# Fixed buffer units for four late expert down-weights, and the order of the layer-1 modulation and projection loads that follow

A Trainium2 kernel in raw Bass, reviewed for correctness before it was run.

## The reference

~~~python
import math
import jax, jax.numpy as jnp
from jax import lax
import numpy as np
D_MODEL = 1024
BATCH = 1
SEQ = 256
DEPTH = 2
A_HEAD_DIM = 64
A_HEADS = D_MODEL // A_HEAD_DIM
DILATED_PAIRS = ((128, 1), (512, 4), (2048, 16))
DBLK = 128
MLA_HEADS = D_MODEL // 64
Q_RANK = 3 * D_MODEL // 8
KV_RANK = D_MODEL // 4
NOPE_DIM = 64
ROPE_DIM = 32
QK_DIM = NOPE_DIM + ROPE_DIM
V_DIM = 64
QBLK = 128
ROPE_THETA = 10000.0
N_EXPERTS = 64
N_GROUPS = 8
TOPK_GROUPS = 4
TOP_K = 6
EXPERT_DIM = D_MODEL // 4
SHARED_DIM = D_MODEL // 4
ROUTED_SCALE = 2.5
EXPERT_BLOCK = 256
NORM_EPS = 1e-6
kernel_name = 'yoco_dilated_mla_moe_adaln_block'
def _layer_split():
    n_a = (DEPTH + 1) // 2
    return n_a, DEPTH - n_a
def rms_norm(x, g):
    x32 = x.astype(jnp.float32)
    y = x32 * lax.rsqrt(jnp.mean(x32 * x32, axis=-1, keepdims=True) + NORM_EPS)
    return (y * g.astype(jnp.float32)).astype(x.dtype)
def apply_rope(t, pos):
    half = t.shape[-1] // 2
    inv = jnp.power(ROPE_THETA, -jnp.arange(half, dtype=jnp.float32) / half)
    ang = pos.astype(jnp.float32)[..., None] * inv
    cos = jnp.cos(ang)[:, :, None, :]
    sin = jnp.sin(ang)[:, :, None, :]
    t1 = t[..., :half].astype(jnp.float32)
    t2 = t[..., half:].astype(jnp.float32)
    return jnp.concatenate([t1 * cos - t2 * sin, t1 * sin + t2 * cos], axis=-1).astype(t.dtype)
def alibi_slopes(n_heads):
    return jnp.exp2(-8.0 * jnp.arange(1, n_heads + 1, dtype=jnp.float32) / n_heads)
def dilated_branch(q, k, v, pos, slopes, dil, span):
    B, S, H, Dh = q.shape
    L = S // dil
    nb = -(-L // DBLK)
    Lp = nb * DBLK
    def residues(t):
        return jnp.swapaxes(t.reshape((B, L, dil) + t.shape[2:]), 1, 2)
    def pad_len(t, front, back):
        widths = [(0, 0)] * t.ndim
        widths[2] = (front, back)
        return jnp.pad(t, widths)
    def key_windows(t):
        t = pad_len(t, DBLK, Lp - L).reshape((B, dil, nb + 1, DBLK) + t.shape[3:])
        return jnp.concatenate([t[:, :, :-1], t[:, :, 1:]], axis=3)
    qb = pad_len(residues(q), 0, Lp - L).reshape(B, dil, nb, DBLK, H, Dh)
    kw = key_windows(residues(k))
    vw = key_windows(residues(v))
    pr = residues(pos)
    pq = pad_len(pr, 0, Lp - L).reshape(B, dil, nb, DBLK)
    pk = key_windows(pr)
    s = jnp.einsum('brnqhd,brnkhd->brnhqk', qb, kw,
                   preferred_element_type=jnp.float32) * (Dh ** -0.5)
    rel = (pq[..., :, None] - pk[..., None, :]).astype(jnp.float32)
    s = s - slopes[:, None, None] * rel[:, :, :, None]
    a_idx = jnp.arange(DBLK)[:, None]
    c_idx = jnp.arange(2 * DBLK)[None, :]
    dist = a_idx - c_idx + DBLK
    key_idx = jnp.arange(nb)[:, None, None] * DBLK + c_idx[None] - DBLK
    valid = (dist >= 0) & (dist <= span) & (key_idx >= 0)
    s = jnp.where(valid[:, None], s, -jnp.inf)
    m = jnp.max(s, axis=-1, keepdims=True)
    p = jnp.exp(s - m)
    l = jnp.sum(p, axis=-1)
    o = jnp.einsum('brnhqk,brnkhd->brnqhd', p.astype(v.dtype), vw,
                   preferred_element_type=jnp.float32)
    o = o / jnp.moveaxis(l, 3, 4)[..., None]
    lse = jnp.moveaxis(m[..., 0] + jnp.log(l), 3, 4)
    def back(t):
        rest = t.shape[4:]
        t = t.reshape((B, dil, Lp) + rest)[:, :, :L]
        return jnp.swapaxes(t, 1, 2).reshape((B, S) + rest)
    return back(o), back(lse)
def dilated_attention(h, pos, w_qkv, q_norm, k_norm, w_o):
    B, S, _ = h.shape
    qkv = (h @ w_qkv).reshape(B, S, 3, A_HEADS, A_HEAD_DIM)
    q = rms_norm(qkv[:, :, 0], q_norm)
    k = rms_norm(qkv[:, :, 1], k_norm)
    v = qkv[:, :, 2]
    slopes = alibi_slopes(A_HEADS)
    outs, lses = [], []
    for win, dil in DILATED_PAIRS:
        o_b, lse_b = dilated_branch(q, k, v, pos, slopes, dil, win // dil)
        outs.append(o_b)
        lses.append(lse_b)
    wts = jax.nn.softmax(jnp.stack(lses), axis=0)
    o = jnp.einsum('gbsh,gbshd->bshd', wts, jnp.stack(outs))
    return o.reshape(B, S, A_HEADS * A_HEAD_DIM).astype(h.dtype) @ w_o
def shared_kv(x, c, pos, kv_ada_w, kv_ada_b, kv_norm_g, kv_w_down, kv_latent_norm,
              kv_w_uk, kv_w_uv, kv_k_norm):
    B, S, _ = x.shape
    mod = jax.nn.silu(c) @ kv_ada_w + kv_ada_b
    shift, scale = jnp.split(mod, 2, axis=-1)
    h = rms_norm(x, kv_norm_g) * (1.0 + scale[:, None]) + shift[:, None]
    down = h @ kv_w_down
    c_kv = rms_norm(down[..., :KV_RANK], kv_latent_norm)
    k_pe = down[..., KV_RANK:]
    k_nope = (c_kv @ kv_w_uk).reshape(B, S, MLA_HEADS, NOPE_DIM)
    v = (c_kv @ kv_w_uv).reshape(B, S, MLA_HEADS, V_DIM)
    k = jnp.concatenate(
        [k_nope, jnp.broadcast_to(k_pe[:, :, None, :], (B, S, MLA_HEADS, ROPE_DIM))], axis=-1)
    k = rms_norm(k, kv_k_norm)
    k = jnp.concatenate([k[..., :NOPE_DIM], apply_rope(k[..., NOPE_DIM:], pos)], axis=-1)
    return k, v
def mla_attention(h, k, v, pos, w_dq, q_latent_norm, w_uq, q_norm, w_o):
    B, S, _ = h.shape
    c_q = rms_norm(h @ w_dq, q_latent_norm)
    q = (c_q @ w_uq).reshape(B, S, MLA_HEADS, QK_DIM)
    q = rms_norm(q, q_norm)
    q = jnp.concatenate([q[..., :NOPE_DIM], apply_rope(q[..., NOPE_DIM:], pos)], axis=-1)
    nq = S // QBLK
    qb = jnp.moveaxis(q.reshape(B, nq, QBLK, MLA_HEADS, QK_DIM), 1, 0)
    key_pos = jnp.arange(S)
    def block(args):
        qi, start = args
        s = jnp.einsum('bqhd,bkhd->bhqk', qi, k,
                       preferred_element_type=jnp.float32) * (QK_DIM ** -0.5)
        mask = (start + jnp.arange(QBLK))[:, None] >= key_pos[None, :]
        p = jax.nn.softmax(jnp.where(mask, s, -jnp.inf), axis=-1)
        return jnp.einsum('bhqk,bkhd->bqhd', p.astype(v.dtype), v)
    o = lax.map(block, (qb, jnp.arange(nq) * QBLK))
    o = jnp.moveaxis(o, 0, 1).reshape(B, S, MLA_HEADS * V_DIM)
    return o @ w_o
def swiglu(x, w_gu, w_dn):
    g, u = jnp.split(x @ w_gu, 2, axis=-1)
    return (jax.nn.silu(g) * u) @ w_dn
def routed_experts(xf, idx, wts, w_gu, w_dn):
    N, D = xf.shape
    E = w_gu.shape[0]
    K = idx.shape[1]
    A = N * K
    e = idx.reshape(-1)
    tok = jnp.repeat(jnp.arange(N, dtype=jnp.int32), K)
    w = wts.reshape(-1)
    order = jnp.argsort(e, stable=True)
    e_s, tok_s, w_s = e[order], tok[order], w[order]
    counts = jnp.bincount(e, length=E)
    padded = ((counts + EXPERT_BLOCK - 1) // EXPERT_BLOCK) * EXPERT_BLOCK
    pad_end = jnp.cumsum(padded)
    pad_start = pad_end - padded
    raw_start = jnp.cumsum(counts) - counts
    dest = pad_start[e_s] + jnp.arange(A) - raw_start[e_s]
    nblk = (A + E * (EXPERT_BLOCK - 1) + EXPERT_BLOCK - 1) // EXPERT_BLOCK
    P = nblk * EXPERT_BLOCK
    buf_tok = jnp.full((P,), N, dtype=jnp.int32).at[dest].set(tok_s)
    buf_w = jnp.zeros((P,), jnp.float32).at[dest].set(w_s.astype(jnp.float32))
    blk_e = jnp.minimum(
        jnp.searchsorted(pad_end, jnp.arange(nblk) * EXPERT_BLOCK, side='right'), E - 1)
    x_pad = jnp.concatenate([xf, jnp.zeros((1, D), xf.dtype)], axis=0)
    def step(acc, inp):
        t, wb, ei = inp
        y = swiglu(x_pad[t], w_gu[ei], w_dn[ei])
        return acc.at[t].add(y.astype(jnp.float32) * wb[:, None]), None
    acc, _ = lax.scan(step, jnp.zeros((N + 1, D), jnp.float32),
                      (buf_tok.reshape(nblk, EXPERT_BLOCK), buf_w.reshape(nblk, EXPERT_BLOCK), blk_e))
    return acc[:N].astype(xf.dtype)
def moe_ffn(h, w_router, router_bias, w_gate_up, w_down, shared_gate_up, shared_down):
    B, S, D = h.shape
    xf = h.reshape(-1, D)
    N = xf.shape[0]
    scores = jax.nn.sigmoid(jnp.einsum('nd,de->ne', xf, w_router,
                                       preferred_element_type=jnp.float32))
    sel = scores + router_bias.astype(jnp.float32)
    grp = sel.reshape(N, N_GROUPS, N_EXPERTS // N_GROUPS)
    gscore = jnp.sum(lax.top_k(grp, 2)[0], axis=-1)
    _, gidx = lax.top_k(gscore, TOPK_GROUPS)
    gmask = jnp.sum(jax.nn.one_hot(gidx, N_GROUPS), axis=1) > 0
    emask = jnp.repeat(gmask, N_EXPERTS // N_GROUPS, axis=1)
    _, idx = lax.top_k(jnp.where(emask, sel, -jnp.inf), TOP_K)
    w = jnp.take_along_axis(scores, idx, axis=1)
    w = w / jnp.sum(w, axis=-1, keepdims=True) * ROUTED_SCALE
    routed = routed_experts(xf, idx, w, w_gate_up, w_down)
    shared = swiglu(xf, shared_gate_up, shared_down)
    return (routed + shared).reshape(B, S, D)
def setup_inputs(seed: int = 0) -> dict:
    key = jax.random.key(seed)
    ks = jax.random.split(key, 40)
    ctr = [0]
    def nxt():
        ctr[0] += 1
        return ks[ctr[0] - 1]
    f32 = jnp.float32
    D = D_MODEL
    n_a, n_b = _layer_split()
    def w(shape, fan_in, scale=1.0):
        return jax.random.normal(nxt(), shape, f32) * (scale * fan_in ** -0.5)
    def gain(shape):
        return 1.0 + 0.05 * jax.random.normal(nxt(), shape, f32)
    def small(shape, s):
        return s * jax.random.normal(nxt(), shape, f32)
    x = jax.random.normal(nxt(), (BATCH, SEQ, D), f32)
    c = jax.random.normal(nxt(), (BATCH, D), f32)
    pos = (jnp.arange(SEQ, dtype=jnp.int32)[None, :]
           + jax.random.randint(nxt(), (BATCH, 1), 0, 64, dtype=jnp.int32))
    return {
        'x': x, 'c': c, 'pos': pos,
        'ada_w': w((DEPTH, D, 6 * D), D, 0.5),
        'ada_b': small((DEPTH, 6 * D), 0.05),
        'norm1_g': gain((DEPTH, D)),
        'norm2_g': gain((DEPTH, D)),
        'a_w_qkv': w((n_a, D, 3 * A_HEADS * A_HEAD_DIM), D),
        'a_q_norm': gain((n_a, A_HEAD_DIM)),
        'a_k_norm': gain((n_a, A_HEAD_DIM)),
        'a_w_o': w((n_a, A_HEADS * A_HEAD_DIM, D), A_HEADS * A_HEAD_DIM),
        'kv_ada_w': w((D, 2 * D), D, 0.5),
        'kv_ada_b': small((2 * D,), 0.05),
        'kv_norm_g': gain((D,)),
        'kv_w_down': w((D, KV_RANK + ROPE_DIM), D),
        'kv_latent_norm': gain((KV_RANK,)),
        'kv_w_uk': w((KV_RANK, MLA_HEADS * NOPE_DIM), KV_RANK),
        'kv_w_uv': w((KV_RANK, MLA_HEADS * V_DIM), KV_RANK),
        'kv_k_norm': gain((QK_DIM,)),
        'b_w_dq': w((n_b, D, Q_RANK), D),
        'b_q_latent_norm': gain((n_b, Q_RANK)),
        'b_w_uq': w((n_b, Q_RANK, MLA_HEADS * QK_DIM), Q_RANK),
        'b_q_norm': gain((n_b, QK_DIM)),
        'b_w_o': w((n_b, MLA_HEADS * V_DIM, D), MLA_HEADS * V_DIM),
        'moe_w_router': w((DEPTH, D, N_EXPERTS), D),
        'moe_router_bias': small((DEPTH, N_EXPERTS), 0.01),
        'moe_w_gate_up': w((DEPTH, N_EXPERTS, D, 2 * EXPERT_DIM), D),
        'moe_w_down': w((DEPTH, N_EXPERTS, EXPERT_DIM, D), EXPERT_DIM),
        'moe_shared_gate_up': w((DEPTH, D, 2 * SHARED_DIM), D),
        'moe_shared_down': w((DEPTH, SHARED_DIM, D), SHARED_DIM),
    }
def reference(x, c, pos, ada_w, ada_b, norm1_g, norm2_g, a_w_qkv, a_q_norm, a_k_norm, a_w_o,
              kv_ada_w, kv_ada_b, kv_norm_g, kv_w_down, kv_latent_norm, kv_w_uk, kv_w_uv,
              kv_k_norm, b_w_dq, b_q_latent_norm, b_w_uq, b_q_norm, b_w_o, moe_w_router,
              moe_router_bias, moe_w_gate_up, moe_w_down, moe_shared_gate_up, moe_shared_down):
    n_a, _ = _layer_split()
    cond = jax.nn.silu(c)
    k_sh = None
    v_sh = None
    for l in range(DEPTH):
        mod = cond @ ada_w[l] + ada_b[l]
        sh1, sc1, g1, sh2, sc2, g2 = [m[:, None, :] for m in jnp.split(mod, 6, axis=-1)]
        if l == n_a:
            k_sh, v_sh = shared_kv(x, c, pos, kv_ada_w, kv_ada_b, kv_norm_g, kv_w_down,
                                   kv_latent_norm, kv_w_uk, kv_w_uv, kv_k_norm)
        h = rms_norm(x, norm1_g[l]) * (1.0 + sc1) + sh1
        if l < n_a:
            y = dilated_attention(h, pos, a_w_qkv[l], a_q_norm[l], a_k_norm[l], a_w_o[l])
        else:
            j = l - n_a
            y = mla_attention(h, k_sh, v_sh, pos, b_w_dq[j], b_q_latent_norm[j], b_w_uq[j],
                              b_q_norm[j], b_w_o[j])
        x = x + g1 * y
        h = rms_norm(x, norm2_g[l]) * (1.0 + sc2) + sh2
        x = x + g2 * moe_ffn(h, moe_w_router[l], moe_router_bias[l], moe_w_gate_up[l],
                             moe_w_down[l], moe_shared_gate_up[l], moe_shared_down[l])
    return x
_drawn_inputs = setup_inputs
def setup_inputs(seed=0):
    import zlib
    import numpy as np
    out = dict(_drawn_inputs(seed))
    spreads = {}
    factors = {'kv_norm_g': 4.284,
     'kv_latent_norm': 3.358,
     'kv_k_norm': 5.584,
     'b_q_latent_norm': 4.97,
     'b_q_norm': 7.57}
    for name, (base, spread) in spreads.items():
        noise = np.random.default_rng([zlib.crc32(name.encode()), seed]).standard_normal(out[name].shape)
        drawn = base * np.exp(spread * noise) if base else spread * noise
        out[name] = __import__('jax').numpy.asarray(drawn.astype(out[name].dtype))
    for name, factor in factors.items():
        out[name] = (out[name] * factor).astype(out[name].dtype)
    return out
~~~

## The kernel before

This version passed the check below.

Parts that the change does not touch are left out, as marked.

~~~python
import itertools
from contextlib import ExitStack
import numpy as np
import concourse.bass as bass
from concourse import mybir
P = 128
F32 = mybir.dt.float32
F32R = mybir.dt.float32r
I32 = mybir.dt.int32
ALU = mybir.AluOpType
ACT = mybir.ActivationFunctionType
AX_X = mybir.AxisListType.X
N = 256
NT = N // P
D = 1024
KT = D // P
H = 16
HD = 64
QR = 384
KVR = 256
ROPE = 32
QK = HD + ROPE
QW = 4 * QK
E = 64
G = 8
TOPG = 4
TOPK = 6
FE = 256
ROUTED_SCALE = 2.5
THETA = 10000.0
EPS = 1e-6
C = 64
ADA = 4 * 512
FIXED = 5
OVER = 32
ITEMS = E + OVER
MASKED = -1e30
ORDER_PS, TABT_PS, PLACES, AT_PS, OVER_PS = 1, 2, 3, 4, 5
FLAGS_SB, TABT_SB, ONEHOT_SB = 1, 2, 3
PI = float(np.float32(3.1415925))
RING = 5
CH = 2048
SC = 3 * P
PASSES, PARTS, RANK_OF = [], [], []
def add_pass(*parts):
    tiles, groups, at = [], [], 0
    tile = min(C, *[width for _, width in parts])
    for rank, width in parts:
        position = len(RANK_OF)
        RANK_OF.append(rank)
        if groups and groups[-1][3] == width:
            groups[-1][2] += 1
        else:
            groups.append([at, position, 1, width])
        for s0 in range(0, width, tile):
            w = min(tile, width - s0)
            tiles.append((at, w, position, s0))
            at += w
    PASSES.append(tiles)
    PARTS.append(groups)
LAST_WIDE = FIXED + 17
def plan_passes():
    wide, narrow = itertools.count(FIXED + 1), itertools.count(LAST_WIDE + 1)
    add_pass((0, 64), (1, 64))
    add_pass((2, 64), (3, 64))
    add_pass((4, 64), (next(narrow), 32), (next(narrow), 32))
    for kind in "qqpqpqpqpxqpqpmpqpq":
        if kind == "q":
            add_pass(*[(next(narrow), 32) for _ in range(4)])
        elif kind == "p":
            add_pass(*[(next(wide), 64) for _ in range(2)])
        elif kind == "m":
            add_pass((next(wide), 64), (next(narrow), 32), (next(narrow), 32))
        else:
            add_pass((FIXED, 96), (E - 1, 32))
plan_passes()
NP = len(PASSES)
SHARED_UP, SHARED_DOWN, RESIDUAL = 4, 6, 17
WHOLE, WHOLE_FROM = 2, 5
def positions(p):
    return sorted({position for _, _, position, _ in PASSES[p]})
PASS_OF = {j: p for p in range(NP) for j in positions(p)}
def weight_items(p):
    js = positions(p)
    if WHOLE_FROM <= p < NP - 1:
        return [("gu", j, WHOLE) for j in js] + [("dn", j, 0) for j in js]
    return [("gu", j, half) for half in range(2) for j in js] + [("dn", j, 0) for j in js]
EARLY_UNITS = ((("dn", 2, 0), 8), (("gu", 1, 0), 9), (("gu", 0, 1), 0), (("gu", 1, 1), 1), (("gu", 2, 0), 2), (("gu", 3, 0), 3),
               (("dn", 0, 0), 10), (("dn", 1, 0), 11))
LATE_UNITS = ((("gu", 0, 0), 18), (("gu", 2, 1), 4), (("gu", 3, 1), 5), (("gu", 4, 0), 6), (("gu", 4, 1), 7))
LAST_UNITS = ((("dn", 3, 0), 12), (("dn", 4, 0), 14))
UNITS = 19
ROWS_UNIT, RING_UNIT = 18, 17
ROUTER_UNIT, HT_UNIT, SECOND_UNIT = 16, 13, 15
PAIRS = 7
SHARED = ("dn", "shared", 0)
def reading_order():
    turns = []
    for p in range(NP):
        if p == SHARED_UP:
            turns.append("shared_up")
        turns += [("gu", p, 0), ("gu", p, 1)]
        if p:
            turns += [("dn", p - 1)] if p == 1 else []
            turns.append(("dn", p))
        if p == SHARED_DOWN:
            turns.append("shared_down")
    return turns
def units_of(item, unit):
    u = unit[item]
    return (u, u + 1) if item[0] == "gu" and item[2] == WHOLE else (u,)
def assign_units():
    turn_of = {turn: i for i, turn in enumerate(reading_order())}
    def turn_read(item):
        kind, j, half = item
        if item == SHARED:
            return turn_of["shared_down"]
        return turn_of[("gu", PASS_OF[j], min(half, 1)) if kind == "gu" else ("dn", PASS_OF[j])]
    unit = dict(EARLY_UNITS + LATE_UNITS + LAST_UNITS)
    users = {u: [item] for item, u in unit.items()}
    signals = {u: [item] for item, u in unit.items()}
    free = {u: turn_read(item) for item, u in unit.items() if u != ROWS_UNIT}
    free.update({SECOND_UNIT: turn_of["shared_up"], HT_UNIT: turn_of["shared_up"], ROUTER_UNIT: -1, RING_UNIT: -1})
    loads = []
    for p in range(2, NP):
        loads.append([item for item in weight_items(p) if item not in unit] + ([SHARED] if p == SHARED_DOWN - 1 else []))
        for item in loads[-1]:
            if item[0] == "gu" and item[2] == WHOLE:
                u = min(range(0, 2 * PAIRS, 2), key=lambda u: (max(free[u], free[u + 1]), u))
            elif WHOLE_FROM <= p < NP - 1:
                u = min(free, key=lambda u: (free[u], u < 2 * PAIRS, u))
            else:
                u = min(free, key=lambda u: (free[u], u))
            unit[item] = u
            for v in units_of(item, unit):
                users.setdefault(v, []).append(item)
                free[v] = turn_read(item)
            signals.setdefault(u, []).append(item)
    return unit, users, signals, loads
UNIT, USERS, SIGNALS, LOADS = assign_units()
CO, _at = {}, 0
for _name, _n in (("ident", P), ("ones", P), ("quarters", 4), ("strips", 1), ("eps", 1), ("halfpi", 1),
                  ("tri", P), ("logcount", SC), ("causal", SC), ("slot1", 96), ("iota", OVER), ("inv", ROPE // 2), ("row", 1),
                  ("bonus_row", E), ("bonus_col", 1), ("rank_of", E)):
    CO[_name] = (_at, _at + _n)
    _at += _n
NCONST = _at
NCONST_A = CO["tri"][0]
VR, _at = {}, 0
for _name, _n in (("ada_b", 96), ("norm1_g", 16), ("norm2_g", 16), ("kv_ada_b", 16), ("kv_norm_g", 8),
                  ("b_q_latent_norm", 3), ("kv_latent_norm", 2), ("a_q_norm", 1),
                  ("a_k_norm", 1), ("b_q_norm", 1), ("kv_k_norm", 1)):
    VR[_name] = (_at, _at + _n)
    _at += _n
NROWS = _at
NROWS_B = NROWS - P
def constants():
    c = np.zeros((P, NCONST), np.float32)
    q = np.arange(P)[:, None]
    k = np.arange(P)[None, :]
    def put(name, value):
        c[:, CO[name][0]:CO[name][1]] = value
    put("ident", q == k)
    put("tri", q < k)
    put("ones", 1.0)
    dist = np.concatenate([q - k, q + P - k, q - k], axis=1)
    seen = (dist <= 128).astype(np.int64) + (dist % 4 == 0) + (dist % 16 == 0)
    put("logcount", np.where((dist >= 0) & (seen > 0), np.log(np.maximum(seen, 1)), MASKED))
    put("causal", np.where(dist >= 0, 0.0, MASKED))
    put("slot1", np.arange(1, 97)[None, :])
    first = lambda e: E - 1 - e + 32768 * np.maximum(FIXED - e, 0)
    put("bonus_row", first(np.arange(E))[None, :])
    put("bonus_col", np.where(q < E, first(q), 0))
# ... lines 174 to 182 left out
def build(nc: bass.Bass, t: dict, out: bass.AP):
    with ExitStack() as ctx:
        sems = {}
        def sem(name):
            if name not in sems:
                sems[name] = ctx.enter_context(nc.semaphore(name))
            return sems[name]
        def sb(name, shape, dt=F32, scope=ctx):
            return scope.enter_context(nc.sbuf_tensor(name, shape, dt))
        bank = [ctx.enter_context(nc.psum_tensor(f"bank{i}", [P, 512], F32)) for i in range(8)]
# ... lines 193 to 226 left out
        with ExitStack() as att:
# ... lines 228 to 250 left out
            with ExitStack() as second:
# ... lines 252 to 256 left out
                def in_kT(*shape):
                    n = int(np.prod(shape))
                    v = flat_kT[:, at[0]:at[0] + n]
                    at[0] += n
                    names = "abcd"[:len(shape)]
                    return v.rearrange(f"p ({' '.join(names)}) -> p {' '.join(names)}", **dict(zip(names, shape)))
                lat_kv = in_kT(NT, KVR)
# ... lines 264 to 321 left out
        def rows_loads():
            loads_a, loads_b = [], []
            for name in ("ada_b", "norm1_g", "norm2_g", "kv_ada_b", "kv_norm_g", "b_q_latent_norm", "kv_latent_norm"):
                r0, r1 = VR[name]
                src = t[name]
                if len(src.shape) == 2:
                    src = src.rearrange("l (k p) -> (l k) p", p=P)
                else:
# ... lines 330 to 332 left out
            for name, n, reps in (("a_q_norm", HD, 2), ("a_k_norm", HD, 2), ("b_q_norm", QK, 1), ("kv_k_norm", QK, 1)):
                src = t[name] if len(t[name].shape) == 2 else t[name].rearrange("(a n) -> a n", a=1)
                r = VR[name][0] - P
                for rep in range(reps):
                    loads_b.append((rows_b[r:r + 1, rep * n:rep * n + n], src))
            return loads_a, loads_b
        ROWS_A, ROWS_B = rows_loads()
# ... lines 340 to 348 left out
        ADA_IN_WO = (3, 5)
        ADA_TURN = {1: 4, 2: 5, 6: 6, 3: 7, 4: 8, 5: 9}
        AMP_TURN = {1: 5, 2: 7, 3: 8}
        SUMS_TURN = {1: 1, 2: 2, 3: 3, 4: 5, 5: 6}
        PART_SUMS = 4
        ROW_TURN = {1: 1, 2: 2, 6: 3, 3: 4, 4: 6, 5: 7}
        PART_ROW = 5
        GATES_BY = {1: 0, 2: 2, 6: 4, 4: 4, 3: 4, 5: 6}
        GATE_GROUP = (1, 2, 4, 5)
        for g in (1, 2, 6):
            ada_chunks(g, 0, KT)
        for l in range(2):
            if l == 1:
                kvd = by_rows(t["kv_w_down"])
                dq = by_rows(t["b_w_dq"][0])
                chunk(("dq", 1, 1), dq[:, KT // 2:KT, :], KT // 2, QR)
                chunk(("dq", 1, 0), dq[:, 0:KT // 2, :], KT // 2, QR)
                chunk(("uk", 1, 0), by_rows(t["kv_w_uk"]), 2, D)
                chunk(("kvd", 1, 1), kvd[:, KT // 2:KT, :], KT // 2, KVR + ROPE)
                chunk(("kvd", 1, 0), kvd[:, 0:KT // 2, :], KT // 2, KVR + ROPE)
                chunk(("uv", 1, 0), by_rows(t["kv_w_uv"]), 2, D)
            wo = by_rows(t["a_w_o"][0] if l == 0 else t["b_w_o"][0])
            sgu = by_rows(t["moe_shared_gate_up"][l])
            def wo_chunk(j):
                chunk(("wo", l, j), wo[:, :, j * 256:(j + 1) * 256], KT, 256)
            def sgu_chunk(j):
                chunk(("sgu", l, j), sgu[:, :, j * 256:(j + 1) * 256], KT, 256)
            g = ADA_IN_WO[l]
            ada_chunks(g, 0, 2)
            wo_chunk(0)
            ada_chunks(g, 2, 3)
            wo_chunk(1)
            if l == 0:
                ada_chunks(g, 3, 5)
                wo_chunk(2)
                ada_chunks(g, 5, 6)
                sgu_chunk(0)
                ada_chunks(g, 6, KT)
                sgu_chunk(1)
            else:
                ada_chunks(g, 3, 4)
                wo_chunk(2)
                ada_chunks(g, 4, KT)
                sgu_chunk(0)
                sgu_chunk(1)
        number = {c[0]: i for i, c in enumerate(chunks)}
        def ring_of(i):
            return (i + 4) % RING
        whole_at = [w.rearrange("p k n -> p (k n)") for w in w_gu_0 + w_gu_1]
        whole_at += [w_gu_x[:, :, :].rearrange("p h n -> p (h n)"), w_dn_both[:, :, :, :].rearrange("p u f d -> p (u f d)"),
                     xn_hT[:, :, :].rearrange("p h n -> p (h n)")]
        unit_at, xg = [], []
        for l in range(2):
            a, b = (ring_of(number[("sgu", l, j)]) for j in range(2))
            free = [r for r in range(RING) if r not in (a, b)]
            halves = [w[:, h * KT // 2:(h + 1) * KT // 2, :].rearrange("p k n -> p (k n)") for w in w_gu_0 + w_gu_1 for h in range(2)]
            unit_at.append(halves + [w_gu_x[:, h, :] for h in range(2)] + [w.rearrange("p f n -> p (f n)") for w in w_dn_0]
                           + [xn_hT[:, 0, :], xn_hT[:, 1, :], ring[:, a, :], ring[:, b, :],
                              gate_all[:, 0:2, :].rearrange("p a d -> p (a d)"), ring[:, free[0], :], w_gu_y[:, :]])
            xg.append([ring[:, r, :].rearrange("p (k c) -> p k c", k=KT) for r in free[1:]])
            if l == 0:
                xg_rings = free[1:]
                unit_of_ring = {free[0]: RING_UNIT, a: 14, b: SECOND_UNIT}
        ADA_4_UNIT = (13, 16, 9, 7, 11, 5, 6, 8)
        ADA_4_ON_PE = (1, 2, 0)
        ADA_4_PE, ADA_4_ACC = len(ADA_4_ON_PE), 4
        ada_4 = [unit_at[1][u] for u in ADA_4_UNIT]
        UQ_UNIT = (0, 1, 2, 10)
        uq_w = [unit_at[1][u][:, 0:3 * QW].rearrange("p (k n) -> p k n", k=3) for u in UQ_UNIT]
        def wait_between(eng, u):
            eng.wait_ge(sem(f"unit_in{u}"), 16 * (len(SIGNALS[u]) + 1))
        def gu_item(j, half):
            return ("gu", j, half) if ("gu", j, half) in UNIT else ("gu", j, WHOLE)
        def gu_half(l, j, half):
            item = gu_item(j, half)
            return unit_at[l][UNIT[item] + (half if item[2] == WHOLE else 0)].rearrange("p (k n) -> p k n", k=KT // 2)
        def down_of(l, item):
            return unit_at[l][UNIT[item]].rearrange("p (f n) -> p f n", f=FE // P)
        def wait_unit(eng, l, item):
            u = UNIT[item]
            eng.wait_ge(sem(f"unit_in{u}"), 16 * (l * (len(SIGNALS[u]) + (u in ADA_4_UNIT + UQ_UNIT)) + SIGNALS[u].index(item) + 1))
        def wait_read(eng, l, item):
            kind, j, half = item
            if item == SHARED:
                eng.wait_ge(sem("shared_done"), l + 1)
            elif kind == "gu":
                eng.wait_ge(sem(f"gu_done{l}"), 2 * PASS_OF[j] + 1 + min(half, 1))
            else:
                eng.wait_ge(sem(f"down_done{l}"), 2 * PASS_OF[j] + 2)
        def slot(name):
            i = number[name]
            _, _, k, n = chunks[i]
            return ring[:, ring_of(i), 0:k * n].rearrange("p (k n) -> p k n", k=k)
        def freed(eng, name):
            i = number[name]
            eng.wait_ge(sem(f"chunk_used{ring_of(i)}"), i // RING + 1)
        wo_last = xn[:, :, :].rearrange("p t d -> p (t d)").rearrange("p (k n) -> p k n", k=KT)
        squares = qT[:, 8:16, :].rearrange("p k n -> p (k n)").rearrange("p (i d) -> p i d", i=4)
        part_sums = small[:, 40:48].rearrange("p (t c) -> p t c", t=NT)
        def ring_pair(r):
            return ring[:, r:r + 2, :].rearrange("p a (k s n) -> p (a k) s n", s=2, n=N)
        def as_block(w):
            return w[:, :, :].rearrange("p a n -> p (a n)").rearrange("p (k s n) -> p k s n", s=2, n=N)
        ada_0 = [ring_pair(0), ring_pair(2), as_block(w_gu_1[1]), as_block(kT)]
        qkv_rows = [qkv_w[j // 2][:, :, :].rearrange("p k n -> p (k n)")[:, (j % 2) * CH:(j % 2 + 1) * CH]
                    .rearrange("p (k n) -> p k n", k=2) for j in range(4)]
        row_of = {g: late_row if g in ADA_IN_WO else ada_row for g in ADA_TURN}
        WO_BANK = (7, 0, 1, 4)
        def piece_sem(n):
            return (4, 16) if n == 2 else (n - 3, 32)
        QKV_BANK = (0, 1, 2, 3, 6)
        XT_BANK = (4, 5, 6, 4)
        GU_BANK = [{1: 2, 2: 4}.get(p, 5) for p in range(NP)]
# ... lines 462 to 468 left out
        def _(sp):
# ... lines 470 to 487 left out
            def unit_load(l, item, e=None):
                kind, j, half = item
                u = UNIT[item]
                for v in units_of(item, UNIT):
                    before = USERS[v].index(item) - 1
                    if before >= 0:
                        wait_read(sp, l, USERS[v][before])
                    elif v == 12:
                        sp.wait_ge(sem("xT_ps"), 4 * (2 * l + 2))
                    elif v == 14:
                        freed(sp, ("sgu", l, 0))
                    elif v in (SECOND_UNIT, HT_UNIT):
                        freed(sp, ("sgu", l, 1))
                    elif v == ROUTER_UNIT:
                        sp.wait_ge(sem("logits"), l + 1)
                if item == SHARED:
                    dst, src = down_of(l, item), by_rows(t["moe_shared_down"][l])
                elif kind == "gu" and half == WHOLE:
                    dst, src = whole_at[u // 2].rearrange("p (k n) -> p k n", k=KT), gu_src[l](e)
                elif kind == "gu":
                    dst, src = gu_half(l, j, half), gu_src[l](e)[:, half * KT // 2:(half + 1) * KT // 2, :]
                else:
# ... lines 510 to 524 left out
            order = [c[0] for c in chunks]
            cut = [number[("dq", 1, 1)], len(order)]
            done = 0
            for l in range(2):
# ... lines 529 to 583 left out
                else:
# ... lines 585 to 589 left out
                    fixed_loads(1, EARLY_UNITS[1:2])
                    load_chunks(order[done:done + 2])
                    sp.wait_ge(sem("ada_4_used"), KT - ADA_4_PE)
                    fixed_loads(1, EARLY_UNITS[0:1])
                    load_chunks(order[done + 2:done + 5])
                    done += 5
                    sp.wait_ge(sem("qk_ss"), 1)
                    wo_last_load(1)
                    for j, i in enumerate((2, 3, 4, 6)):
                        sp.wait_ge(sem("uq_ps"), j + 1)
                        fixed_loads(1, EARLY_UNITS[i:i + 1])
                    sp.wait_ge(sem("ada_sums"), SUMS_TURN[4])
                    fixed_loads(1, EARLY_UNITS[7:8])
                    load_chunks(order[done:cut[l]])
                    done = cut[l]
                sp.wait_ge(sem("x_part"), 8 * l + 4)
                if l == 0:
                    sp.wait_ge(sem("ada_sums"), SUMS_TURN[3])
                else:
                    sp.wait_ge(sem("gate_ps"), 8)
                fixed_loads(l, LATE_UNITS)
                fixed_loads(l, LAST_UNITS)
                sp.wait_ge(sem("order"), l + 1)
                for items in LOADS:
                    index = {j: sp.value_load(tab_i[0:1, j:j + 1], min_val=0, max_val=E - 1)
                             for j in sorted({j for _, j, _ in items if j != "shared"})}
                    for item in items:
                        if items is LOADS[-1] and item[0] == "dn":
                            last_down(l, item, index[item[1]], 0)
                        else:
                            unit_load(l, item, index.get(item[1]))
                    if items is LOADS[-1]:
                        for item in items:
                            if item[0] == "dn":
                                last_down(l, item, index[item[1]], 1)
                def ada_4_load(k):
                    u = ADA_4_UNIT[k]
                    wait_read(sp, 0, USERS[u][-1])
                    sp.dma_start(ada_4[k].rearrange("p (a n) -> p a n", a=1),
                                 t["ada_w"][1].rearrange("(p k) n -> p k n", k=KT)[:, k:k + 1, ADA:2 * ADA])\
                      .then_inc(sem(f"unit_in{u}"), 16)
                def unit_ring_load(name):
                    wait_read(sp, 0, USERS[unit_of_ring[ring_of(number[name])]][-1])
                    load_chunks([name])
                if l == 0:
                    ada_4_load(1)
                    ada_4_load(2)
                    unit_ring_load(("kvd", 1, 0))
                    sp.wait_ge(sem("gu_done0"), 2 * (NP - 2))
                    load_chunks([("kvd", 1, 1)])
                    ada_4_load(3)
                    ada_4_load(6)
                    ada_4_load(7)
                    ada_4_load(0)
                    unit_ring_load(("dq", 1, 0))
                    unit_ring_load(("dq", 1, 1))
                sp.wait_ge(sem("table"), l + 1)
                sp.wait_ge(sem(f"gu_done{l}"), 2 * NP)
                sp.wait_ge(sem(f"down_done{l}"), 2 * NP)
                trips = sp.value_load(tab_i[0:1, ITEMS:ITEMS + 1], min_val=NP, max_val=NP + OVER // 2)
                with sp.If(trips > NP):
                    with sp.Fori(NP, trips) as p:
                        sp.wait_ge(sem(f"gu_done{l}"), 2 * p)
                        sp.wait_ge(sem(f"down_done{l}"), 2 * p)
                        for u in range(2):
                            e = sp.value_load(tab_i[0:1, bass.ds(2 * p + (E + u - 2 * NP), 1)], min_val=0, max_val=E - 1)
                            sp.dma_start(w_gu_0[u][:, :, :], gu_src[l](e)).then_inc(sem(f"over_in{l}"), 16)
                            sp.dma_start(w_dn_0[u], dn_src[l](e)).then_inc(sem(f"over_in{l}"), 16)
                if l == 0:
                    sp.wait_ge(sem("routed"), 4)
                    ada_4_load(4)
                    ada_4_load(5)
                    load_chunks([("uk", 1, 0)])
                    for j, u in enumerate(UQ_UNIT):
                        sp.dma_start(uq_w[j], by_rows(t["b_w_uq"][0])[:, :, j * QW:(j + 1) * QW])\
                          .then_inc(sem(f"unit_in{u}"), 16)
                    done += RING
            for half in range(2):
                c = slice(half * 512, (half + 1) * 512)
                sp.wait_ge(sem("x_part"), 13 + half)
                sp.wait_ge(sem("x_act"), 1 + half)
                sp.dma_start(out[0].rearrange("(t p) d -> p t d", p=P)[:, :, c], x[:, :, c]).then_inc(sem("stored"), 16)
            sp.wait_ge(sem("stored"), 32)
        @block.tensor
        def _(pe):
            def use(name):
                i = number[name]
                pe.wait_ge(sem(f"chunk_in{ring_of(i)}"), 16 * (i // RING + 1))
                return slot(name)
            def used(name, ins):
                ins.then_inc(sem(f"chunk_used{ring_of(number[name])}"), 1)
            def mm(o, a, b, first, last):
                return nc.tensor.matmul(o, a, b, start=first, stop=last)
            def tr(o, a, rows=P):
                return nc.tensor.transpose(o, a, const("ident")[0:rows, 0:rows])
            def fill(n, w=None, b=5):
                w = cst if w is None else w
                for _ in range(n):
                    mm(bank[b][:, 0:N], w[:, 0:P], w[:, 0:N], True, True)
            def ada_4_steps():
                for k in ADA_4_ON_PE:
                    wait_between(pe, ADA_4_UNIT[k])
                    for q in range(4):
                        last = mm(bank[7][32 * q:32 * q + 1, :], csilu[:, k:k + 1], ada_4[k][:, q * 512:(q + 1) * 512],
                                  k == ADA_4_ON_PE[0], k == ADA_4_ON_PE[-1])
                last.then_inc(sem("ada_sums"), 1)
            def norm_transposes(n):
                if n == 2:
                    ada_4_steps()
                if n != 3:
                    fill(1)
                for j in range(4):
                    if j % 2 == 0:
                        pe.wait_ge(sem("xn_ready"), 2 * n + 1 + j // 2)
                    for kk in range(2):
                        for ti in range(NT):
                            k = 2 * j + kk
                            last = tr(bank[j][:, kk * N + ti * P:kk * N + (ti + 1) * P], xn[:, ti, k * P:(k + 1) * P])
                    last.then_inc(sem("xT_ps"), 1)
            def ada_columns(g, b=7):
                pe.wait_ge(sem("row_sb"), ROW_TURN[g] + 1)
                for m in range(4):
                    last = mm(bank[b][:, m:m + 13:4], row_of[g][:, m * P:(m + 1) * P], const("quarters"), True, True)
                last.then_inc(sem("ada_ps"), 1)
            def ada_sums(g):
                pe.wait_ge(sem("mod_sb"), ADA_TURN[g])
                pe.wait_ge(sem("gate_sb"), GATES_BY[g])
                if g == 4:
                    pe.wait_ge(sem("ada_4_used"), KT - ADA_4_PE)
                else:
                    freed(pe, ("ada", g, KT - 1))
                if g in ADA_IN_WO:
                    pe.wait_ge(sem("x_part"), 8 * ADA_IN_WO.index(g) + 1)
                sums = ada_4[ADA_4_ACC] if g == 4 else acc
                for q in range(4):
                    last = mm(bank[7][32 * q:32 * q + 1, :], const("ones")[:, 0:1], sums[:, q * 512:(q + 1) * 512], True, True)
                last.then_inc(sem("ada_sums"), 1)
            def ada_steps(g, k0, k1):
                for k in range(k0, k1):
                    w = use(("ada", g, k))
                    for q in range(4):
                        last = mm(bank[7][32 * q:32 * q + 1, :], csilu[:, k:k + 1], w[:, 0, q * 512:(q + 1) * 512], k == 0,
                                  k == KT - 1)
                    used(("ada", g, k), last)
            def gate_half(n, half, b=7):
                g = GATE_GROUP[n]
                q = 2 * (n % 2) + half
                if n != 1:
                    pe.wait_ge(sem("mod_sb"), ADA_TURN[g] + 1)
                if n != 1 and b == 7:
# ... lines 740 to 751 left out
            def attention(l, q_of, k_of):
                heads, pairs = H * l, H // 2 * l
                def scores(g):
                    if g >= 2:
                        pe.wait_ge(sem("s_ready"), heads + 2 * g - 2)
                    elif l == 1 and g == 1:
                        pe.wait_ge(sem("mT_act"), 8)
                        pe.wait_ge(sem("mT_dve"), 8)
# ... lines 760 to 845 left out
            def experts(l):
# ... lines 847 to 897 left out
                def gate_up(p, halves=(0, 1)):
                    if p >= 3:
                        pe.wait_ge(sem(f"st_ready{l}"), p)
                    for half in halves:
                        pe.wait_ge(sem(f"xg_ready{l}"), 1 + half if p == 0 else 2 * (p // 2) + 2)
                        for j in positions(p):
                            if half == 0 or gu_item(j, half)[2] != WHOLE:
                                wait_unit(pe, l, gu_item(j, half))
                        for kk in range(KT // 2):
# ... lines 907 to 935 left out
                def down(p):
                    pe.wait_ge(sem(f"hhT_sb{l}"), p + 1)
                    for j in positions(p):
                        wait_unit(pe, l, ("dn", j, 0))
                    if p == NP - 1:
                        for f in range(2):
                            if f == 1:
                                pe.wait_ge(sem("last_in"), 16 * len(positions(p)) * (l + 1))
                            for half in range(2):
                                for c0, w, j, _ in PASSES[p]:
                                    last = mm(bank[6 + half][c0:c0 + w, :], hhT[:, f, c0:c0 + w],
                                              down_of(l, ("dn", j, 0))[:, f, half * 512:(half + 1) * 512], f == 0, f == 1)
                                if f == 1:
                                    last.then_inc(sem(f"down_done{l}"), 1)
                        return
                    for half in range(2):
                        if half == 1 and 2 <= p < NP - 2:
                            pe.wait_ge(sem(f"xg_ready{l}"), p + 3)
                        for f in range(2):
                            for c0, w, j, _ in PASSES[p]:
                                last = mm(bank[6 + half][c0:c0 + w, :], hhT[:, f, c0:c0 + w],
                                          down_of(l, ("dn", j, 0))[:, f, half * 512:(half + 1) * 512], f == 0, f == 1)
                        last.then_inc(sem(f"down_done{l}"), 1)
                def shared_down():
# ... lines 960 to 1029 left out
                for p in range(2, NP):
# ... lines 1031 to 1034 left out
                    if p == 2:
                        gate_up(p, (1,))
                    elif p == NP - 1:
                        gate_up(p, (0,))
                    else:
# ... lines 1040 to 1102 left out
            def qkv_block(j, cs):
                pe.wait_ge(sem("hT_dve"), j + 1)
                pe.wait_ge(sem(f"qkv_in{j}"), 16)
                for c in cs:
# ... lines 1107 to 1111 left out
                    if j == 3:
                        last.then_inc(sem("qkv_ps"), 1)
                    elif c == 3:
                        last.then_inc(sem("qkv_rows_used"), 1)
            pe.wait_ge(sem("bank_zero"), 3)
            fill(12, gate_all[:, 0, :])
            pe.wait_ge(sem("const_in"), 16)
            pe.wait_ge(sem("rows_in"), 16 * len(ROWS_A))
            tr(bank[0][:, 0:P], rows_a[:, :]).then_inc(sem("vcol_ps"), 1)
            fill(5)
# ... lines 1122 to 1129 left out
            for j in range(4):
# ... lines 1131 to 1138 left out
                if j > 0:
                    qkv_block(j, (3,))
            pe.wait_ge(sem("rows_b_in"), 16 * len(ROWS_B))
            nc.tensor.transpose(bank[5][:, 0:NROWS_B], rows_b[0:NROWS_B, :], const("ident")[0:NROWS_B, 0:NROWS_B])\
                .then_inc(sem("vcol_ps"), 1)
# ... lines 1144 to 1194 left out
            for j in range(2):
                pe.wait_ge(sem("hT_dve"), 7 + j)
                pe.wait_ge(sem("hT_act"), 3 + j)
                down_half("kvd", j, hkvT, 4, KVR + ROPE)
            pe.wait_ge(sem("row_sb"), PART_ROW + 1)
            pe.wait_ge(sem("hT_dve"), 10)
            pe.wait_ge(sem("hT_act"), 6)
            down_half("dq", 0, hT, 6, QR)
            pe.wait_ge(sem("lat_n"), 1)
            for kk in range(2):
                for ti in range(NT):
                    last = tr(bank[0][:, kk * N + ti * P:kk * N + (ti + 1) * P], lat_kv[:, ti, kk * P:(kk + 1) * P])
            last.then_inc(sem("latT_ps"), 1)
            down_half("dq", 1, hT, 6, QR)
            pe.wait_ge(sem("latT_sb"), 1)
            w_uk = use(("uk", 1, 0))
# ... lines 1211 to 1232 left out
            MT_BANK = ((0, 2), (1, 3), (0, 2), (1, 3), (0, 2), (1, 3), (4, 5), (6, 3))
# ... lines 1234 to 1256 left out
        def _(act):
            A = ["act", 0, act]
# ... lines 1259 to 1269 left out
            def norm_root(n):
                if n == 0:
                    act.wait_ge(sem("x_in"), 16)
                    act.wait_ge(sem("const_in"), 16)
                    for ti in range(NT):
                        link(A, nc.scalar.activation(hT[:, 0:D // N, :].rearrange("p k n -> p (k n)"), x[:, ti, :], ACT.Square,
                                                     accum_out=small[:, ti:ti + 1]))
                elif n == 2:
                    for half in range(2):
                        for ti in range(NT):
# ... lines 1280 to 1349 left out
            def experts(l):
# ... lines 1351 to 1380 left out
                for p in range(NP):
                    if p >= 2:
                        silu(p, GU_BANK[p])
                    if p == 0:
                        y_high(0)
                        gathered(1, 0, (4, 2))
                    elif p == 1:
                        gathered(1, 1, (4, 3))
                    elif p < NP - 2:
                        gathered(p // 2 + 1, p % 2)
                    if p:
# ... lines 1392 to 1440 left out
            copy(ada_row[:, :], bank[7][:, :]).then_inc(sem("row_sb"), 1)
            after(("kvd", 1, 1))
            for ti in range(NT):
                nc.scalar.activation(junk[:, 512 + ti * ROPE:512 + (ti + 1) * ROPE], bank[4 + ti][:, KVR:KVR + ROPE], ACT.Square,
# ... lines 1445 to 1451 left out
            last.then_inc(sem("latT_sb"), 1)
            after(("dq", 1, 1))
            for ti in range(NT):
                link(A, nc.scalar.activation(junk[:, 0:QR], bank[6 + ti][:, 0:QR], ACT.Square, accum_out=small[:, 10 + ti:11 + ti]))
# ... lines 1456 to 1498 left out
        def _(dve):
            V = ["dve", 0, dve]
# ... lines 1501 to 1533 left out
            def ada_4_step(k):
                wait_between(dve, ADA_4_UNIT[k])
                acc_4, w = ada_4[ADA_4_ACC], ada_4[k]
                if k == ADA_4_PE:
                    ins = v.tensor_scalar(w, w, csilu[:, k:k + 1], None, ALU.mult)
                elif k == ADA_4_ACC:
                    ins = v.scalar_tensor_tensor(out=acc_4, in0=w, scalar=csilu[:, k:k + 1], in1=ada_4[ADA_4_PE], op0=ALU.mult,
                                                 op1=ALU.add)
                else:
                    ins = v.scalar_tensor_tensor(out=acc_4, in0=w, scalar=csilu[:, k:k + 1], in1=acc_4, op0=ALU.mult, op1=ALU.add)
                ins.then_inc(sem("ada_4_used"), 1)
                dve.wait_ge(sem("ada_4_used"), k + 1 - ADA_4_PE)
            def norm_scale(n):
                if n:
# ... lines 1548 to 1852 left out
            BY_DVE = {c: chunks_1_2[c + 1:c + 2] for c in range(4)}
# ... lines 1854 to 1903 left out
            ada_4_step(4)
            after(("kvd", 1, 1))
            dve.wait_ge(sem("lat_rt"), 1)
            for ti in range(NT):
# ... lines 1908 to 1923 left out
            def rotate(a, b, fs, shape):
                names = "abc"[:len(shape) - 1]
                sizes = dict(zip(names, shape[1:]))
                r = [rt[:, n, 0:int(np.prod(shape[1:]))].rearrange(f"p ({' '.join(names)}) -> p {' '.join(names)}", **sizes)
# ... lines 1928 to 1935 left out
            ada_4_step(6)
            after(("dq", 1, 1))
            latent_norm(1, lat_q, 16, 6, QR)
            ada_4_step(7)
# ... lines 1940 to 1997 left out
_INS = ["x", "c", "pos", "ada_w", "ada_b", "norm1_g", "norm2_g", "a_w_qkv", "a_q_norm", "a_k_norm", "a_w_o", "kv_ada_w",
# ... lines 1999 to 2001 left out
def kernel(**inputs):
# ... lines 2003 to 2006 left out
    for name in _INS + ["consts"]:
        a = np.ascontiguousarray(constants() if name == "consts" else inputs[name])
        arrays[f"in_{name}"] = a
        tensors[name] = nc.dram_tensor(f"in_{name}", a.shape, mybir.dt.from_np(a.dtype), kind="ExternalInput").ap()
    out = nc.dram_tensor("out", (1, N, D), F32, kind="ExternalOutput").ap()
# ... lines 2012 to 2015 left out
~~~

## The change

The change pins four late down-projection blocks, positions 50, 52, 57 and 58, to the units `SECOND_UNIT` and `HT_UNIT`, so that these two buffers come free in a better order at the end of layer 0. The `ada_4` chunks 0, 1 and 2 can then be loaded and consumed by TensorE in natural order, so the `ADA_4_ON_PE` permutation goes away. The ring loads of `kvd` and `dq` move to where their buffers are expected to be free, so that SP waits less between the layers.

~~~diff
--- before.py
+++ after.py
@@ -92,8 +92,9 @@
 UNITS = 19
 ROWS_UNIT, RING_UNIT = 18, 17
 ROUTER_UNIT, HT_UNIT, SECOND_UNIT = 16, 13, 15
 PAIRS = 7
+AT_END = {("dn", 50, 0): SECOND_UNIT, ("dn", 52, 0): HT_UNIT, ("dn", 57, 0): SECOND_UNIT, ("dn", 58, 0): HT_UNIT}
 SHARED = ("dn", "shared", 0)
 def reading_order():
     turns = []
     for p in range(NP):
@@ -124,9 +125,11 @@
     loads = []
     for p in range(2, NP):
         loads.append([item for item in weight_items(p) if item not in unit] + ([SHARED] if p == SHARED_DOWN - 1 else []))
         for item in loads[-1]:
-            if item[0] == "gu" and item[2] == WHOLE:
+            if item in AT_END:
+                u = AT_END[item]
+            elif item[0] == "gu" and item[2] == WHOLE:
                 u = min(range(0, 2 * PAIRS, 2), key=lambda u: (max(free[u], free[u + 1]), u))
             elif WHOLE_FROM <= p < NP - 1:
                 u = min(free, key=lambda u: (free[u], u < 2 * PAIRS, u))
             else:
@@ -409,10 +412,9 @@
             if l == 0:
                 xg_rings = free[1:]
                 unit_of_ring = {free[0]: RING_UNIT, a: 14, b: SECOND_UNIT}
         ADA_4_UNIT = (13, 16, 9, 7, 11, 5, 6, 8)
-        ADA_4_ON_PE = (1, 2, 0)
-        ADA_4_PE, ADA_4_ACC = len(ADA_4_ON_PE), 4
+        ADA_4_PE, ADA_4_ACC = 3, 4
         ada_4 = [unit_at[1][u] for u in ADA_4_UNIT]
         UQ_UNIT = (0, 1, 2, 10)
         uq_w = [unit_at[1][u][:, 0:3 * QW].rearrange("p (k n) -> p k n", k=3) for u in UQ_UNIT]
         def wait_between(eng, u):
@@ -631,19 +633,18 @@
                 def unit_ring_load(name):
                     wait_read(sp, 0, USERS[unit_of_ring[ring_of(number[name])]][-1])
                     load_chunks([name])
                 if l == 0:
-                    ada_4_load(1)
-                    ada_4_load(2)
-                    unit_ring_load(("kvd", 1, 0))
+                    for k in range(ADA_4_PE):
+                        ada_4_load(k)
                     sp.wait_ge(sem("gu_done0"), 2 * (NP - 2))
                     load_chunks([("kvd", 1, 1)])
                     ada_4_load(3)
+                    unit_ring_load(("kvd", 1, 0))
+                    unit_ring_load(("dq", 1, 0))
+                    unit_ring_load(("dq", 1, 1))
                     ada_4_load(6)
                     ada_4_load(7)
-                    ada_4_load(0)
-                    unit_ring_load(("dq", 1, 0))
-                    unit_ring_load(("dq", 1, 1))
                 sp.wait_ge(sem("table"), l + 1)
                 sp.wait_ge(sem(f"gu_done{l}"), 2 * NP)
                 sp.wait_ge(sem(f"down_done{l}"), 2 * NP)
                 trips = sp.value_load(tab_i[0:1, ITEMS:ITEMS + 1], min_val=NP, max_val=NP + OVER // 2)
@@ -686,13 +687,13 @@
                 w = cst if w is None else w
                 for _ in range(n):
                     mm(bank[b][:, 0:N], w[:, 0:P], w[:, 0:N], True, True)
             def ada_4_steps():
-                for k in ADA_4_ON_PE:
+                for k in range(ADA_4_PE):
                     wait_between(pe, ADA_4_UNIT[k])
                     for q in range(4):
                         last = mm(bank[7][32 * q:32 * q + 1, :], csilu[:, k:k + 1], ada_4[k][:, q * 512:(q + 1) * 512],
-                                  k == ADA_4_ON_PE[0], k == ADA_4_ON_PE[-1])
+                                  k == 0, k == ADA_4_PE - 1)
                 last.then_inc(sem("ada_sums"), 1)
             def norm_transposes(n):
                 if n == 2:
                     ada_4_steps()
~~~

## The check

The check is the build for the chip, then a run in the instruction-level simulator with its race detector on. The run must end, and the outputs must be finite and agree with the reference within bounds. The ways it can end:

A. it passes
B. a data race: two accesses to the same memory (SBUF, PSUM or DRAM) that nothing orders, a PSUM bank conflict among them
C. a semaphore race: a wait that different increments can meet, or an increment or clear that is not ordered with a wait and can change what the wait sees
D. deadlock or hang: instructions wait on each other for ever, whether the build finds the cycle, the simulator stops, or the run times out
E. NaN or inf turns up in an output or on the way
F. wrong values: finite, but they differ from the reference by more than the check allows
G. a read of memory that was never written or still holds another tile's data, or an access out of bounds
H. the build refuses the kernel: no space, an operand or instruction that the hardware rules do not allow, or a check of the builder such as low-precision accumulation
I. the chip stops the program with an error

## The review, before the run

The riskiest part is `assign_units`. It is a greedy allocator, and four of its choices are now forced by `AT_END`. Every later choice reads `free`, so the whole tail has to be recomputed.

**Passes and turns.** `plan_passes` gives 22 passes. Pass 15 holds positions 43-46, 16 holds 47-48, 17 holds 49-51, 18 holds 52-53, 19 holds 54-57, and 20 holds 58-59. From pass 7 on, the second gate/up turn of pass p is 24+3(p-7) and its down turn is 25+3(p-7).

**State entering pass 17, same before and after.** Units 0-5 are at 48, 6-9 at 51, 10-11 at 52, 12-13 at 48 (`gu` 46), and 14-17 at 49 (`dn` 43-46).

**Old allocation.**
- Pass 17: `dn` 49→12, 50→13, 51→14.
- Pass 18: 52→15, 53→16.
- Pass 19: 54→17, 55→14, 56→12, 57→13.
- Pass 20: 58→15.

`AT_END` therefore exchanges 13 and 15 for exactly the four blocks of passes 17 to 20 that used them. The neighbouring blocks are not pinned.

**New allocation.**
- Pass 17: `gu` takes 0-5 (now 54). 49→12 (55), and 50 is forced to 15 (55). For 51 the minimum is now unit 13, still at 48, instead of 14 at 49, so 51→13 (55).
- Pass 18: `gu` takes 6-9 (57). 52 is forced to 13, behind 51, and 13 becomes 58. 53→14 (58).
- Pass 19: `gu` takes 10-11 and 0-5 (60). 54→16 and 55→17, both from 49. For 56 the lowest value is 55, held by units 12 and 15. The key `(free[u], u < 2 * PAIRS, u)` prefers False, so 56→15. Then 57 is forced to `SECOND_UNIT`, which is also 15.

Two blocks of the same pass now share one buffer, and nothing in `assign_units` rejects that.

**Consequence.** `USERS[15]` holds `dn` 56 directly followed by `dn` 57. In `unit_load` for 57, SP runs `wait_read(sp, l, USERS[v][before])`, which is `eng.wait_ge(sem(f"down_done{l}"), 2 * PASS_OF[j] + 2)`, or `down_done0 >= 40`.

`down(p)` increments that semaphore twice per pass, so 40 is reached only when `down(19)` ends. But `down(19)` begins with `wait_unit(pe, l, ("dn", j, 0))` for every j in 54-57. For 57 that needs the next 16 on `unit_in15`, which only the DMA SP has not yet issued can supply.

SP waits for PE and PE waits for SP. The later loads sit behind SP in program order. This happens already in layer 0, on every input.

**The other forced sharing is safe.** `dn` 52 behind `dn` 51 in unit 13 makes SP wait for `down_done0 >= 36`. Everything `down(17)` needs, and the pass-18 `gu` loads, were issued earlier. It costs time but cannot block.

**Checked and found safe.**
- Shapes: a down block is 2×1024 = 2048 columns, the size of units 13 and 15.
- Overwrite: `dn` 57 is not written over `dn` 56 unordered; the wait that orders them is the one that blocks. That leaves no race at this buffer.
- Semaphore counts: `SIGNALS[u].index(item)` follows load order, so each `unit_in` target names one load.
- `ada_4_steps`: chunks 0, 1, 2 with start at k == 0 and stop at `k == ADA_4_PE - 1` form one proper accumulation. As the Trainium skill's PSUM page explains, a matmul with start set resets the written bits of its bank and quadrant, and here the first matmul in each quadrant of bank 7 still does. The order only changes rounding.
- DVE: `ada_4_step` still handles k = 3 to 7 with `ADA_4_PE` 3 and `ADA_4_ACC` 4.
- Moved ring loads: each keeps its `wait_read`, and `chunk_in` is counted per ring slot. They come after the block in any case.

The place that deserves least trust is `u = AT_END[item]`, which ignores `free`.

Chances: A 3%, B 1%, C 1%, D 92%, E 0.5%, F 1%, G 0.5%, H 0.5%, I 0.5%.

Forecast: D

## The result

The version deadlocked.

~~~text
DeadlockException: Deadlock detected!
simulate(): machine quiescent with 52 timeline(s) still parked — deadlock:
  core 0 I-10851: parked on SemWait { wait: SyncWait { sync_type: semaphore, id: 152, ant_name: Some("down_done0"), wait_mode: sem_ge_imm, wait_value: Some(39), wait_reg: None }, receive_overhead_ns: 7 }
  core 0 I-10853: parked on DeviceAcquire { device: Engine { engine: DVE, component: WAIT_STAGE }, role: OTHER, parts: DeviceParts { mask: 65535, mode: 0 } }
  core 0 I-10855: parked on DeviceAcquire { device: Engine { engine: DVE, component: WAIT_STAGE }, role: OTHER, parts: DeviceParts { mask: 65535, mode: 0 } }
  core 0 I-10857: parked on DeviceAcquire { device: Engine { engine: DVE, component: WAIT_STAGE }, role: OTHER, parts: DeviceParts { mask: 65535, mode: 0 } }
  core 0 I-10859: parked on DeviceAcquire { device: Engine { engine: DVE, component: WAIT_STAGE }, role: OTHER, parts: DeviceParts { mask: 65535, mode: 0 } }
  core 0 I-11954: parked on SemWait { wait: SyncWait { sync_type: semaphore, id: 96, ant_name: Some("barrier_Pool_Activation_PE_DVE_SP_gather"), wait_mode: sem_ge_imm, wait_value: Some(4), wait_reg: None }, receive_overhead_ns: 8 }
  core 0 I-12124: parked on SemWait { wait: SyncWait { sync_type: semaphore, id: 152, ant_name: Some("down_done0"), wait_mode: sem_ge_imm, wait_value: Some(40), wait_reg: None }, receive_overhead_ns: 0 }
  core 0 I-6000: parked on DeviceAcquire { device: Engine { engine: PE, component: WAIT_STAGE }, role: OTHER, parts: DeviceParts { mask: 65535, mode: 0 } }
  core 0 I-6000: parked on SemWait { wait: SyncWait { sync_type: semaphore, id: 153, ant_name: Some("unit_in15"), wait_mode: sem_ge_imm, wait_value: Some(128), wait_reg: None }, receive_overhead_ns: 29 }
  core 0 I-6001: parked on DeviceAcquire { device: Engine { engine: PE, component: WAIT_STAGE }, role: OTHER, parts: DeviceParts { mask: 65535, mode: 0 } }
  core 0 I-6002: parked on DeviceAcquire { device: Engine { engine: PE, component: WAIT_STAGE }, role: OTHER, parts: DeviceParts { mask: 65535, mode: 0 } }
  core 0 I-6003: parked on DeviceAcquire { device: Engine { engine: PE, component: WAIT_STAGE }, role: OTHER, parts: DeviceParts { mask: 65535, mode: 0 } }
  core 0 I-6004: parked on DeviceAcquire { device: Engine { engine: PE, component: WAIT_STAGE }, role: OTHER, parts: DeviceParts { mask: 65535, mode: 0 } }
  core 0 I-6005: parked on DeviceAcquire { device: Engine { engine: PE, component: WAIT_STAGE }, role: OTHER, parts: DeviceParts { mask: 65535, mode: 0 } }
[cut]
~~~

## The repair

A later version passed the same check. Against the failing version:

~~~diff
--- before.py
+++ after.py
@@ -87,19 +87,20 @@
     return [("gu", j, half) for half in range(2) for j in js] + [("dn", j, 0) for j in js]
 EARLY_UNITS = ((("dn", 2, 0), 8), (("gu", 1, 0), 9), (("gu", 0, 1), 0), (("gu", 1, 1), 1), (("gu", 2, 0), 2), (("gu", 3, 0), 3),
                (("dn", 0, 0), 10), (("dn", 1, 0), 11))
 LATE_UNITS = ((("gu", 0, 0), 18), (("gu", 2, 1), 4), (("gu", 3, 1), 5), (("gu", 4, 0), 6), (("gu", 4, 1), 7))
 LAST_UNITS = ((("dn", 3, 0), 12), (("dn", 4, 0), 14))
 UNITS = 19
 ROWS_UNIT, RING_UNIT = 18, 17
 ROUTER_UNIT, HT_UNIT, SECOND_UNIT = 16, 13, 15
 PAIRS = 7
-AT_END = {("dn", 50, 0): SECOND_UNIT, ("dn", 52, 0): HT_UNIT, ("dn", 57, 0): SECOND_UNIT, ("dn", 58, 0): HT_UNIT}
+AT_END = {("dn", j, 0): u for j, u in zip(range(49, 60), (12, SECOND_UNIT, 14, HT_UNIT, ROUTER_UNIT, RING_UNIT, 14, 12, SECOND_UNIT, HT_UNIT,
+                                                           ROUTER_UNIT))}
 SHARED = ("dn", "shared", 0)
 def reading_order():
     turns = []
     for p in range(NP):
         if p == SHARED_UP:
             turns.append("shared_up")
         turns += [("gu", p, 0), ("gu", p, 1)]
         if p:
             turns += [("dn", p - 1)] if p == 1 else []
~~~

## Why

The cause is one line added to `assign_units`, `u = AT_END[item]`, together with a table that pins only four blocks. The forced choice ignores `free`, while the blocks next to it in load order are still placed greedily from the `free` values the pins have shifted.

The allocator can be run by hand. Entering pass 17, units 12 and 13 are free at turn 48 and units 14 to 17 at 49. The dn placements then go as follows.

- Pass 17: 49→12, 50→15 by force, and 51→13. Unit 13 is the lowest because the pin moved 50 away from it. All three units become 55.
- Pass 18: 52→13 by force (58), 53→14 (58).
- Pass 19: 54→16 and 55→17. For 56, units 12 and 15 tie at 55, and the key `(free[u], u < 2 * PAIRS, u)` prefers 15. Then 57 goes to 15 by force.

Positions 54 to 57 all belong to pass 19, so `dn` 56 and `dn` 57 now share one buffer within one pass.

In SP's code, `unit_load` for 57 runs `wait_read` on the previous user of unit 15 before it issues its DMA. That user is 56, so the wait is `2 * PASS_OF[j] + 2` = 2·19+2 = 40 on `down_done0`. In TensorE's code, `down(19)`, after its wait on `hhT_sb0`, runs `wait_unit(pe, l, ("dn", j, 0))` for every position of the pass, and only afterwards issues the matmuls that increment `down_done0` to 39 and 40.

Up to block 57, unit 15 receives, in load order, `dn` 17, 25, 30, 38, 44, 50, 56 and 57. Block 57 has index 7, so in layer 0 its target is 16·(7+1) = 128.

The tool shows both ends: `unit_in15` with `wait_value: Some(128)`, beside instructions queued at PE's wait stage, and `down_done0` with `wait_value: Some(40)`. SP cannot issue the load until `down(19)` ends, and `down(19)` cannot start until that load lands. The instruction waiting for 39, beside instructions held at DVE's wait stage, fits a consumer of the first half of `down(19)`. That is a consequence.

The repair rewrites only `AT_END`. It pins all of 49 to 59 to units 12, 15, 14, 13, 16, 17, 14, 12, 15, 13 and 16. This is the placement the greedy rule gave before the change, with 13 and 15 exchanged.

Pass 19 then uses 17, 14, 12 and 15, all different. The previous user of unit 15 before 57 is 50, in pass 17, so SP waits for 36, which `down(17)` supplies. This is a cure: no wait was weakened, and the shared buffer is gone. The entry that separates the pair is 56→12, with 57 still on 15. The entry 51→14 keeps 51 off unit 13 but would not have been enough alone: for 56, units 12 and 15 would still tie at 55 and the key would still take 15.

The other edits of the change stay in the passing version and have no part in the fault. They are the removal of `ADA_4_ON_PE`, the natural order in `ada_4_steps`, and the moved `kvd`, `dq` and `ada_4` loads.

The tool list is cut and does not name the engine of the instruction parked on 40. That it is SP's load of 57 follows from the code and the matching value. By hand, pinning only 56→12 as well gives pass 19 the units 16, 17, 12 and 15, all different; that was not run.

## On a chip

The chip would hang too: SP and TensorE wait on each other's semaphores, and in the code as printed anything else that raises either count comes later in the same two instruction streams. This rests on the kernel's waits and increments and on the Trainium skill's page on debugging hangs, which lists an unsatisfiable set of semaphore waits as a cause; no chip run is shown.

## The review in hindsight

The review was right, and for the right reason. The deciding step was recomputing the greedy allocator after the pins instead of reading the table as a plain exchange of two units: "For 56 the lowest value is 55, held by units 12 and 15", then 57 forced onto 15 as well. From there it derived `down_done0 >= 40` against the wait at the head of `down(19)`, and the tool printed the 40.

It left PE's target as the next 16 on `unit_in15`. Counting the eight users of unit 15 up to `dn` 57 gives 128, the number in the message. That is an omission, and it did not affect the conclusion. Its remark that `dn` 52 behind `dn` 51 in unit 13 costs time but cannot block agrees with the run, which got past that load to pass 19.

## What to carry to other kernels

When some choices of a greedy allocator are overridden, rerun it for every later item: a pin changes the state from which the unpinned neighbours choose. Then check that the items one step needs all at once have distinct buffers. If a load waits until the previous user's step has finished, and that step waits for all its loads before it starts, two of its items in one buffer block each other for ever. An assertion at build time that no unit appears twice among one pass's down blocks would catch this (not run).
